# A change to a kernel

A Trainium2 kernel in Tile for eight cores. Each change is traced through the code before it is run; then its result is given, and at the end why.

## The reference

~~~python
import jax, jax.numpy as jnp
from jax import lax
import numpy as np
D_MODEL = 2048
BATCH = 1
SEQ = 256
DEPTH = 1
HEAD_DIM = 128
N_HEADS_TOTAL = D_MODEL // HEAD_DIM
NA_HEADS = N_HEADS_TOTAL // 2
GQA_HEADS = N_HEADS_TOTAL - NA_HEADS
GQA_KV_HEADS = max(1, GQA_HEADS // 4)
NA_WIDTH = NA_HEADS * HEAD_DIM
GQA_WIDTH = GQA_HEADS * HEAD_DIM
GQA_KV_WIDTH = GQA_KV_HEADS * HEAD_DIM
MIX_WIDTH = NA_WIDTH + GQA_WIDTH
IN_PROJ_WIDTH = 3 * NA_WIDTH + GQA_WIDTH + 2 * GQA_KV_WIDTH
GRID_W = 64
NA_KH_MAX = 8
NA_KW = 16
Q_BLOCK = 128
ROPE_THETA = 10000.0
D_FF = ((8 * D_MODEL // 3) + 255) // 256 * 256
CONV_W = 3
EPS = 1e-6
kernel_name = "hybrid_natten_gqa_convffn_encoder"
def rms_norm(x, g):
    xf = x.astype(jnp.float32)
    y = xf * lax.rsqrt(jnp.mean(xf * xf, axis=-1, keepdims=True) + EPS)
    return (y * g.astype(jnp.float32)).astype(x.dtype)
def neighbourhood_attention(q, k, v, rpb):
    B, S, H, Dh = q.shape
    rows = S // GRID_W
    kh = min(NA_KH_MAX, rows)
    qg = q.reshape(B, rows, GRID_W, H, Dh)
    kg = k.reshape(B, rows, GRID_W, H, Dh)
    vg = v.reshape(B, rows, GRID_W, H, Dh)
    r = jnp.arange(rows)
    row_start = jnp.clip(r - kh // 2, 0, rows - kh)
    row_idx = row_start[:, None] + jnp.arange(kh)[None, :]
    c = jnp.arange(GRID_W)
    col_start = jnp.clip(c - NA_KW // 2, 0, GRID_W - NA_KW)
    col_in = (c[None, :] >= col_start[:, None]) & (c[None, :] < col_start[:, None] + NA_KW)
    k_rows = kg[:, row_idx]
    v_rows = vg[:, row_idx]
    scores = jnp.einsum('brqhd,brikhd->bhrqik', qg, k_rows).astype(jnp.float32) * (HEAD_DIM ** -0.5)
    dr = row_idx - r[:, None] + (NA_KH_MAX - 1)
    dc = jnp.clip(c[None, :] - c[:, None], -(NA_KW - 1), NA_KW - 1) + (NA_KW - 1)
    bias = rpb.astype(jnp.float32)[:, dr[:, None, :, None], dc[None, :, None, :]]
    bias = jnp.where(col_in[:, None, :], bias, -jnp.inf)
    scores = scores + bias[None]
    p = jax.nn.softmax(scores.reshape(B, H, rows, GRID_W, kh * GRID_W), axis=-1)
    p = p.reshape(B, H, rows, GRID_W, kh, GRID_W).astype(v.dtype)
    out = jnp.einsum('bhrqik,brikhd->brqhd', p, v_rows)
    return out.reshape(B, S, H, Dh)
def axial_rope_tables(S):
    t = jnp.arange(S)
    row = (t // GRID_W).astype(jnp.float32)
    col = (t % GRID_W).astype(jnp.float32)
    axis_dim = HEAD_DIM // 2
    inv_freq = 1.0 / (ROPE_THETA ** (jnp.arange(0, axis_dim, 2, dtype=jnp.float32) / axis_dim))
    ang = jnp.concatenate([row[:, None] * inv_freq[None, :], col[:, None] * inv_freq[None, :]], axis=-1)
    return jnp.cos(ang), jnp.sin(ang)
def apply_rope(x, cos, sin):
    xf = x.astype(jnp.float32).reshape(*x.shape[:-1], HEAD_DIM // 2, 2)
    x0, x1 = xf[..., 0], xf[..., 1]
    cb = cos[None, :, None, :]
    sb = sin[None, :, None, :]
    out = jnp.stack([x0 * cb - x1 * sb, x0 * sb + x1 * cb], axis=-1)
    return out.reshape(x.shape).astype(x.dtype)
def gqa_attention(q, k, v):
    B, S, Hq, Dh = q.shape
    Hkv = k.shape[2]
    g = Hq // Hkv
    nb = S // Q_BLOCK
    qb = q.reshape(B, nb, Q_BLOCK, Hkv, g, Dh).transpose(1, 0, 2, 3, 4, 5)
    def block(qi):
        s = jnp.einsum('bqkgd,bskd->bkgqs', qi, k).astype(jnp.float32) * (HEAD_DIM ** -0.5)
        p = jax.nn.softmax(s, axis=-1).astype(v.dtype)
        return jnp.einsum('bkgqs,bskd->bqkgd', p, v)
    o = lax.map(block, qb)
    return o.transpose(1, 0, 2, 3, 4, 5).reshape(B, S, Hq, Dh)
def depthwise_conv_centred(u, w, b):
    C = u.shape[-1]
    y = lax.conv_general_dilated(
        u, w[:, None, :].astype(u.dtype), window_strides=(1,),
        padding=[(CONV_W // 2, CONV_W // 2)],
        dimension_numbers=('NWC', 'WIO', 'NWC'), feature_group_count=C)
    return y + b.astype(u.dtype)
def hybrid_layer(x, ln1_g, w_in, na_rpb, q_norm_g, k_norm_g, na_out_g, gqa_out_g,
                 w_out, ln2_g, w_up, conv_w, conv_b, w_down, cos, sin):
    B, S, _ = x.shape
    h = rms_norm(x, ln1_g)
    proj = h @ w_in
    o1 = NA_WIDTH
    o2 = o1 + NA_WIDTH
    o3 = o2 + NA_WIDTH
    o4 = o3 + GQA_WIDTH
    o5 = o4 + GQA_KV_WIDTH
    na_q = proj[..., :o1].reshape(B, S, NA_HEADS, HEAD_DIM)
    na_k = proj[..., o1:o2].reshape(B, S, NA_HEADS, HEAD_DIM)
    na_v = proj[..., o2:o3].reshape(B, S, NA_HEADS, HEAD_DIM)
    g_q = proj[..., o3:o4].reshape(B, S, GQA_HEADS, HEAD_DIM)
    g_k = proj[..., o4:o5].reshape(B, S, GQA_KV_HEADS, HEAD_DIM)
    g_v = proj[..., o5:].reshape(B, S, GQA_KV_HEADS, HEAD_DIM)
    na_o = neighbourhood_attention(na_q, na_k, na_v, na_rpb).reshape(B, S, NA_WIDTH)
    g_q = apply_rope(rms_norm(g_q, q_norm_g), cos, sin)
    g_k = apply_rope(rms_norm(g_k, k_norm_g), cos, sin)
    gqa_o = gqa_attention(g_q, g_k, g_v).reshape(B, S, GQA_WIDTH)
    mixed = jnp.concatenate([rms_norm(na_o, na_out_g), rms_norm(gqa_o, gqa_out_g)], axis=-1)
    x = x + mixed @ w_out
    h2 = rms_norm(x, ln2_g)
    u = depthwise_conv_centred(h2 @ w_up, conv_w, conv_b)
    gate = u[..., :D_FF]
    val = u[..., D_FF:]
    x = x + (jax.nn.silu(gate) * val) @ w_down
    return x
def setup_float32(seed: int = 0) -> dict:
    key = jax.random.key(0)
    ks = jax.random.split(key, 16)
    f32 = jnp.float32
    def nrm(k, shape, scale):
        return jax.random.normal(k, shape, f32) * scale
    def gain(k, shape):
        return 1.0 + 0.02 * jax.random.normal(k, shape, f32)
    return {
        "x": jax.random.normal(ks[0], (BATCH, SEQ, D_MODEL), f32),
        "ln1_g": gain(ks[1], (DEPTH, D_MODEL)),
        "w_in": nrm(ks[2], (DEPTH, D_MODEL, IN_PROJ_WIDTH), D_MODEL ** -0.5),
        "na_rpb": nrm(ks[3], (DEPTH, NA_HEADS, 2 * NA_KH_MAX - 1, 2 * NA_KW - 1), 0.1),
        "q_norm_g": gain(ks[4], (DEPTH, HEAD_DIM)),
        "k_norm_g": gain(ks[5], (DEPTH, HEAD_DIM)),
        "na_out_g": gain(ks[6], (DEPTH, NA_WIDTH)),
        "gqa_out_g": gain(ks[7], (DEPTH, GQA_WIDTH)),
        "w_out": nrm(ks[8], (DEPTH, MIX_WIDTH, D_MODEL), MIX_WIDTH ** -0.5),
        "ln2_g": gain(ks[9], (DEPTH, D_MODEL)),
        "w_up": nrm(ks[10], (DEPTH, D_MODEL, 2 * D_FF), D_MODEL ** -0.5),
        "conv_w": nrm(ks[11], (DEPTH, CONV_W, 2 * D_FF), CONV_W ** -0.5),
        "conv_b": nrm(ks[12], (DEPTH, 2 * D_FF), 0.02),
        "w_down": nrm(ks[13], (DEPTH, D_FF, D_MODEL), D_FF ** -0.5),
        "final_g": gain(ks[14], (D_MODEL,)),
    }
def reference_float32(x, ln1_g, w_in, na_rpb, q_norm_g, k_norm_g, na_out_g, gqa_out_g,
              w_out, ln2_g, w_up, conv_w, conv_b, w_down, final_g):
    S = x.shape[1]
    cos, sin = axial_rope_tables(S)
    for l in range(DEPTH):
        x = hybrid_layer(x, ln1_g[l], w_in[l], na_rpb[l], q_norm_g[l], k_norm_g[l],
                         na_out_g[l], gqa_out_g[l], w_out[l], ln2_g[l], w_up[l],
                         conv_w[l], conv_b[l], w_down[l], cos, sin)
    return rms_norm(x, final_g)
_drawn_inputs = setup_float32
def setup_float32(seed=0):
    import zlib
    import numpy as np
    out = dict(_drawn_inputs(seed))
    spreads = {}
    factors = {'q_norm_g': 5.338,
     'k_norm_g': 4.671,
     'na_out_g': 5.085,
     'gqa_out_g': 5.213,
     'ln2_g': 4.785,
     'conv_b': 5.165,
     'final_g': 2.792}
    for name, (base, spread) in spreads.items():
        noise = np.random.default_rng([zlib.crc32(name.encode()), seed]).standard_normal(out[name].shape)
        drawn = base * np.exp(spread * noise) if base else spread * noise
        out[name] = __import__('jax').numpy.asarray(drawn.astype(out[name].dtype))
    for name, factor in factors.items():
        out[name] = (out[name] * factor).astype(out[name].dtype)
    return out
def setup_inputs():
    return {k: jnp.asarray(v).astype(jnp.bfloat16) for k, v in setup_float32(0).items()}
def reference(**inputs):
    out = reference_float32(**{k: v.astype(jnp.float32) for k, v in inputs.items()})
    return jax.tree.map(lambda v: v.astype(jnp.bfloat16), out)
~~~

## The kernel

This version passes the check below. Parts that the changes do not touch are left out, as marked.

~~~python
import numpy as np
import ml_dtypes
from concourse import bass, mybir
from concourse.libnrt import PhysicalAddress, get_dma_mask_from_physical, logical_to_physical_core_id
AF = mybir.ActivationFunctionType
ALU = mybir.AluOpType
AX = mybir.AxisListType
BF = mybir.dt.bfloat16
FH = mybir.dt.float16
F32 = mybir.dt.float32
ET = mybir.EngineType
ALL8 = ("core_a", "core_b", "hbm")
COL8 = ("hbm", "core_a", "core_b")
D = 2048
EPS = 1e-6
SC = float(128 ** -0.5)
def input_shard_spec():
    return {
        "x": (None, None, "hbm"),
        "ln1_g": (None, "hbm"),
        "w_in": (None, "hbm", None),
        "na_rpb": (None, ALL8, None, None),
# ... lines 23 to 26 left out
        "w_down": (None, None, COL8),
        "final_g": (COL8,),
    }
def _tables():
    t = np.arange(256)
    row, col = (t // 64).astype(np.float32), (t % 64).astype(np.float32)
    inv = 1.0 / (np.float32(10000.0) ** (np.arange(0, 64, 2, dtype=np.float32) / 64))
    ang = np.concatenate([row[:, None] * inv[None], col[:, None] * inv[None]], -1)
    cos, sin = np.cos(ang), np.sin(ang)
    cs = np.stack([cos, sin], 1).reshape(2, 128, 2, 64).transpose(1, 0, 2, 3).reshape(128, 256)
    c = np.arange(64)
    st = np.clip(c - 8, 0, 48)
    inside = (c[None] >= st[:, None]) & (c[None] < st[:, None] + 16)
    mask = np.where(inside, 0.0, -1e30).astype(np.float32)
    mask = np.concatenate([mask[::-1], mask[::-1]], 0)
    flip = np.kron(np.eye(2), np.eye(64)[::-1])
    tab2 = np.concatenate([mask, flip], 1)
    return np.ascontiguousarray(cs.astype(np.float16)), np.ascontiguousarray(tab2.astype(ml_dtypes.bfloat16))
def kernel(tc, ins, outs):
    nc = tc.nc
    out = outs[0]
    PE, DV, AC, GP, SP = nc.tensor, nc.vector, nc.scalar, nc.gpsimd, nc.sync
    ident_d = nc.inline_tensor(np.eye(128, dtype=ml_dtypes.bfloat16), name="ident_c")
    tab_d, tab2_d = [nc.inline_tensor(a, name=f"tab_c{i}") for i, a in enumerate(_tables())]
    scr = nc.dram_tensor("rpb_scr", [15, 128], BF)
    with (
        tc.sbuf_pool(name="sb", bufs=1) as sb,
        tc.sbuf_pool(name="wk", bufs=2) as wk,
        tc.psum_pool(name="ps", bufs=1) as ps,
    ):
        def T(shape, dt, name, tag=None):
            return sb.tile(shape, dt, name=name, tag=tag or name)
        def acc(shape, dt=F32, bufs=5):
            return ps.tile(shape, dt, name="acc", tag="acc", bufs=bufs)
        def tpt(shape, dt=BF):
            return ps.tile(shape, dt, name="tp", tag="tp", bufs=2)
        ctx = tc.manual_schedule(engines={ET.PE, ET.Activation, ET.DVE, ET.Pool})
        ctx.__enter__()
        rp = T([15, 128], BF, "rp")
# ... lines 66 to 68 left out
        wm = ps.tile([128, 256], F32, name="wm", tag="wm", bufs=1)
        def warm(n):
            for _ in range(n):
                PE.matmul(wm[:], wz[:, 0:128], wz[:], start=True, stop=True)
        warm(15)
        xf = T([128, 2, 1024], BF, "xf")
        xv = ins["x"][0].rearrange("(t p) c -> p t c", p=128)
        ident = T([128, 128], BF, "ident")
        GP.dma_start(out=ident[:], in_=ident_d[:])
        tv = T([12, 128], BF, "tv")
        GP.dma_start(out=tv[0:8, :], in_=ins["ln1_g"][0].rearrange("(k p) -> k p", p=128))
        for e, t in ((SP, 0), (AC, 1)):
            e.dma_start(out=xf[:, t], in_=xv[:, t])
        AC.dma_start(out=rp[:, 48:79], in_=ins["na_rpb"][0, 0])
        AC.preload_act_table_set("natural_log_exp_and_others")
        pid = nc.sync.partition_id()
# ... lines 85 to 93 left out
        lsc = T([128, 1], F32, "lsc")
        DV.memset(lsc[:], float(np.log(SC)))
        win = T([128, 8, 1152], BF, "win", "big")
        wi = ins["w_in"][0].rearrange("(k p) c -> p k c", p=128)
        pr = pid // 2
        kv = pid // 4
        CH = ((0, 2), (2, 3), (5, 3))
        def load_in(c, w, ks, src):
            SP.dma_start(out=win[:, ks, c:c + w], in_=wi[:, ks, bass.ds(src, w)])
        tab = T([128, 256], FH, "tab")
        tab2 = T([128, 192], BF, "tab2")
        for k0, kn in CH:
            ks = slice(k0, k0 + kn)
            load_in(896, 256, ks, pr * 256 + 3072)
            load_in(768, 128, ks, kv * 128 + pr % 2 * 256 + 4096)
            if k0 == 2:
                SP.dma_start(out=tab[:], in_=tab_d[:])
        for i in range(2):
            for k0, kn in CH:
                load_in(i * 256, 256, slice(k0, k0 + kn), pr * 256 + i * 1024)
        SP.dma_start(out=tv[8:10, :], in_=ins["ln2_g"][0].rearrange("(k p) -> k p", p=128))
        SP.dma_start(out=tv[10:11, :], in_=ins["na_out_g"][:, :])
        SP.dma_start(out=tv[11:12, :], in_=ins["gqa_out_g"][:, :])
        gq1 = T([1, 256], BF, "gq1")
        GP.dma_start(out=gq1[:, 0:128], in_=ins["q_norm_g"][0:1, :])
        GP.dma_start(out=gq1[:, 128:256], in_=ins["k_norm_g"][0:1, :])
        ones_r = T([1, 128], BF, "ones_r")
        DV.memset(ones_r[:], 1.0)
        braw = T([128, 2, 4, 64], BF, "braw")
        identh = T([128, 128], FH, "identh")
        gqf = T([128, 2, 128], BF, "gqf")
        Ct = T([128, 2, 2, 128], FH, "Ct")
        St = T([128, 2, 2, 128], FH, "St")
        def gloads():
            GP.dma_start(out=scr[:, :], in_=rp[:])
        def bloads(gate):
            DV.tensor_copy(tab2[:, 0:1], gate)
            DV.tensor_copy(braw[:, 0, :, 0], gate.broadcast_to([128, 4]))
            SP.dma_start(out=tab2[:], in_=tab2_d[:])
            brow(SP, 0)
        def brow(eng, qb):
            for r in range(2):
                src = bass.AP(tensor=scr, offset=(7 - 2 * qb - r) * 128, ap=[[1, 64], [128, 4], [1, 64]])
                eng.dma_start(out=braw[64 * r:64 * r + 64, qb], in_=src)
        cst = tab[:].rearrange("p (t a c) -> p t a c", t=2, a=2)
        gqn = T([128, 2, 128], BF, "gqn")
        gn_ = gqn[:].rearrange("p q (i two) -> p q i two", two=2)
        gv_ = gqf[:].rearrange("p q (i two) -> p q i two", two=2)
        def ctable():
            for t in range(2):
                cv = Ct[:, t].rearrange("p q (i two) -> p q i two", two=2)
                for e in range(2):
                    GP.tensor_tensor(out=cv[:, :, :, e], in0=cst[:, t, 0].unsqueeze(1).broadcast_to([128, 2, 64]), in1=gv_[:, :, :, e], op=ALU.mult)
        def stable():
            for t in range(2):
                sv = St[:, t].rearrange("p q (i two) -> p q i two", two=2)
                for e in range(2):
                    DV.tensor_tensor(out=sv[:, :, :, e], in0=cst[:, t, 1].unsqueeze(1).broadcast_to([128, 2, 64]), in1=(gn_, gv_)[e][:, :, :, 1 - e], op=ALU.mult)
        wout = T([128, 16, 256], BF, "wout")
        wo = ins["w_out"][0].rearrange("(k p) c -> p k c", p=128)
        wup = T([128, 16, 1408], BF, "wup")
        wtl = T([128, 16, 128], BF, "wtl")
        wu = ins["w_up"][0].rearrange("(k p) c -> p k c", p=128)
        cw = T([8, 704], BF, "cw")
        cwi, cbi = ins["conv_w"][0], ins["conv_b"]
        fg = T([128, 256], BF, "fg")
        small = []
        for h in range(2):
            small.append((cw[h * 4:h * 4 + 3, :], cwi[:, bass.ds(pid * 704 + h * 5632, 704)]))
            small.append((cw[h * 4 + 3:h * 4 + 4, :], cbi[0:1, bass.ds(pid * 704 + h * 5632, 704)]))
        def load_up(part, ks, n=4, hs=(0, 1)):
            c0, cn = ((0, 256), (256, 448))[part]
            for k in range(*ks, n):
                for h in hs:
                    SP.dma_start(out=wup[:, k:k + n, h * 704 + c0:h * 704 + c0 + cn], in_=wu[:, k:k + n, bass.ds(pid * 704 + h * 5632 + c0, cn)])
# ... lines 169 to 171 left out
        rx = T([128, 4, 2, 128], FH, "rx")
# ... lines 173 to 185 left out
        with tc.collective(replica_groups=G8, sems=26, shared_outs=[t[:] for t in shared]) as cc:
            sems = list(cc.sems)
            def bcast(dst, src, s, pat="R p f -> S p R f"):
                return cc.remote_dma_broadcast_einops(dst, src, remote_sem=s, repeat=pat)
            def psend(*moves):
                s = sems.pop(0)
                for arm in tc.SwitchCoreId([ET.Pool], n=128):
                    for dst, src, d in moves:
                        p = logical_to_physical_core_id(arm.logical ^ d, 0, trn_type="TRN2")
                        pa = PhysicalAddress.from_phys(p)
                        cc.remote_dma(dst, src, remote_sem=s, pid=pa.pnc, routing_id=pa.rid,
                                      dma_engine_mask=get_dma_mask_from_physical(arm.pa.phys, p))
                cc.wait_inc(s, 16 * len(moves), acquire=[m[0] for m in moves])
            def rstd(dst, mean):
                AC.activation(out=dst, in_=mean, func=AF.Ln, bias=eps[:])
                AC.activation(out=dst, in_=dst, func=AF.Exp, scale=-0.5)
# ... lines 202 to 213 left out
            def htrans(k2):
                tp = tpt([128, 2, 256])
                for kk in range(2):
                    k = 2 * k2 + kk
                    for t in range(2):
                        PE.transpose(tp[:, kk, t * 128:(t + 1) * 128], xf[:, t, k * 128:(k + 1) * 128], ident[:])
                for kk in range(2):
                    k = 2 * k2 + kk
                    if k2 % 2:
                        AC.activation(out=hT[:, k], in_=tp[:, kk], func=AF.Copy, scale=vec[:, k:k + 1])
                    else:
                        DV.tensor_scalar(out=hT[:, k], in0=tp[:, kk], scalar1=vec[:, k:k + 1], scalar2=None, op0=ALU.mult)
            gps = acc([128, 256])
            G = [acc([128, 384]) for _ in range(2)]
            Qa, Ka = [acc([128, 2, 256]) for _ in range(2)]
            def proj_g(ks, ts=(0, 1)):
                for k in ks:
                    for t in ts:
                        PE.matmul(G[t][:], hT[:, k, t * 128:(t + 1) * 128], win[:, k, 768:1152], start=k == 0, stop=False)
            def proj_v(ks):
                for k in ks:
                    for t in range(2):
                        PE.matmul(VN[:, t], hT[:, k, t * 128:(t + 1) * 128], win[:, k, 512:768], start=k == 0 and t == 0, stop=k == 7 and t == 1)
            def proj_qk(i, ks):
                A = (Qa, Ka)[i]
                for k in ks:
                    for hh in range(2):
                        c0 = i * 256 + hh * 128
                        PE.matmul(A[:, hh], win[:, k, c0:c0 + 128], hT[:, k], start=k == 0 and hh == 0, stop=k == 7 and hh == 1)
            htrans(0)
            htrans(1)
            warm(1)
            proj_g((0,))
            PE.matmul(gps[:], ones_r[:], gq1[:], start=True, stop=True)
            htrans(2)
            AC.activation(out=gqf[:].rearrange("p a c -> p (a c)"), in_=gps[:], func=AF.Copy)
            AC.activation(out=gqn[:].rearrange("p a c -> p (a c)"), in_=gps[:], func=AF.Copy, scale=-1.0)
            proj_g((1,))
            VN = acc([128, 2, 256])
            htrans(3)
            proj_g((2, 3))
            ssa = T([128, 2], F32, "ssa")
            DV.tensor_tensor(out=ssa[:], in0=rs[:], in1=ssq1[:], op=ALU.add)
            r1 = T([128, 2], F32, "r1")
            rstd(r1[:], ssa[:])
            def rowdiag(r, name):
                hi = T([128, 2], BF, name + "h")
                DV.tensor_copy(hi[:], r[:])
                hf = T([128, 2, 2], F32, name + "hf")
                DV.tensor_copy(hf[:, 0], hi[:])
                DV.tensor_tensor(out=hf[:, 1], in0=r[:], in1=hf[:, 0], op=ALU.subtract)
                dg = T([128, 2, 2, 128], BF, name + "d", "dg")
                for i in range(2):
                    for t in range(2):
                        DV.tensor_scalar(out=dg[:, i, t], in0=ident[:], scalar1=hf[:, i, t:t + 1], scalar2=None, op0=ALU.mult)
                return dg
            def rowmm(dg):
                rbp = tpt([128, 256], F32)
                for i in range(2):
                    PE.matmul(rbp[:], ones_k[:], dg[:, i].rearrange("p t f -> p (t f)"), start=i == 0, stop=i == 1)
                return rbp
            def rowcast(r, name):
                rbp = rowmm(rowdiag(r, name))
                rb = T([128, 256], F32, name)
                DV.tensor_copy(rb[:], rbp[:])
                return rb
            ctable()
            stable()
            proj_g((4,))
            r1d = rowdiag(r1, "r1b")
            for c0, cn in ((128, 256), (0, 128)):
                for t in range(2):
                    for k in range(5, 8):
                        PE.matmul(G[t][:, c0:c0 + cn], hT[:, k, t * 128:(t + 1) * 128], win[:, k, 768 + c0:768 + c0 + cn], start=False, stop=k == 7 and c0 == 0)
            r1p = rowmm(r1d)
            s_g = T([128, 2, 128], FH, "s_g")
            o_g = T([128, 2, 128], FH, "o_g")
            s_v = T([128, 2, 128], FH, "s_v")
            o_v = T([128, 2, 128], FH, "o_v")
            o_qk = T([128, 2, 256], FH, "o_qk")
            s_qk = T([128, 2, 256], FH, "s_qk")
            ha, hv = pid_a % 2, pid_v % 2
            def evac(t, o, i):
                if t == 0:
                    AC.activation(out=o, in_=i, func=AF.Copy, scale=r1[:, 0:1])
                else:
                    DV.tensor_scalar(out=o, in0=i, scalar1=r1[:, 1:2], scalar2=None, op0=ALU.mult)
            for t in range(2):
                evac(t, s_g[:, t], G[t][:, bass.ds((1 - (ha, hv)[t]) * 128 + 128, 128)])
                evac(t, rx[:, 0, t], G[t][:, 0:128])
            psend((rx[:, 1], rx[:, 0], 1), (rx[:, 2], rx[:, 0], 2), (rx[:, 3], rx[:, 0], 3), (rgq[:], s_g[:], 1))
            DV.tensor_copy(win[:, 0:8:4, 512], s_g[:, :, 0])
            for t in range(2):
                evac(t, o_g[:, t], G[t][:, bass.ds((ha, hv)[t] * 128 + 128, 128)])
            for k0 in (0, 4):
                load_in(512, 256, slice(k0, k0 + 4), pr * 256 + 2048)
            bloads(s_g[:, 1, 0:1])
            DV.tensor_copy(wout[:, 0:16:2, 0], s_g[:, 1, 0:8])
            for k0 in (8, 10, 12, 14, 0, 2, 4, 6):
                SP.dma_start(out=wout[:, k0:k0 + 2], in_=wo[:, k0:k0 + 2])
            xo = T([128, 2, 256], BF, "xo")
            DV.tensor_copy(xo[:, :, 0], s_g[:, :, 0])
            r1b = T([128, 256], F32, "r1b")
            DV.tensor_copy(r1b[:], r1p[:])
            SP.dma_start(out=xo[:], in_=xv[:, :, bass.ds(pr * 256, 256)])
            proj_qk(0, range(8))
            proj_qk(1, range(6))
            qk_flat = [A[:].rearrange("p h c -> p (h c)") for A in (Qa, Ka)]
            def part_qk(i):
                DV.scalar_tensor_tensor(out=s_qk[:, i], in0=qk_flat[i][:, bass.ds((1 - hv) * 256, 256)], scalar=SC if i == 0 else 1.0, in1=r1b[:], op0=ALU.mult, op1=ALU.mult)
            def own_qk(i):
                DV.scalar_tensor_tensor(out=o_qk[:, i], in0=qk_flat[i][:, bass.ds(hv * 256, 256)], scalar=SC if i == 0 else 1.0, in1=r1b[:], op0=ALU.mult, op1=ALU.mult)
            def send_v():
                for t in range(2):
                    AC.activation(out=s_v[:, t], in_=VN[:, t, bass.ds((1 - ha) * 128, 128)], func=AF.Copy, scale=r1[:, t:t + 1])
                psend((rvv[:], s_v[:], 1))
            def own_v():
                for t in range(2):
                    AC.activation(out=o_v[:, t], in_=VN[:, t, bass.ds(ha * 128, 128)], func=AF.Copy, scale=r1[:, t:t + 1])
            rxf = rx[:].rearrange("p d t c -> p (d t c)")
            av, ap_ = pid_v // 2 % 2, pid_p // 2 % 2
            xg = T([128, 2, 2, 128], FH, "xg")
# ... lines 336 to 347 left out
            P = [[T([128, 256], FH, f"P{g}{qb}") for qb in range(2)] for g in range(2)]
            PT = [[T([128, 256], FH, f"PT{g}{kb}") for kb in range(2)] for g in range(2)]
            S = [[None] * 2 for g in range(2)]
            O = [None] * 2
# ... lines 352 to 354 left out
            def gtrans(q):
                tp = tpt([128, 256], F32 if q else FH)
                for t in range(2):
                    if q:
                        PE.matmul(tp[:, t * 128:(t + 1) * 128], gr[:, t, 1], dgk[:, t], start=True, stop=True)
                    else:
                        PE.transpose(tp[:, t * 128:(t + 1) * 128], gr[:, t, 0], identh[:])
                return tp
            def scores(g, qbs=None):
                for qb in (range(2) if g else (qbs,)):
                    if g:
                        S[g][qb] = acc([128, 256])
                    PE.matmul(S[g][qb][:], qkT[g][:, 0, qb * 128:(qb + 1) * 128], qkT[g][:, 1], start=g == 1, stop=True)
            def sbias(qb):
                S[0][qb] = acc([128, 256])
                sv = S[0][qb][:].rearrange("p (a b) -> p a b", a=4)
                PE.matmul(S[0][qb][:], tab2[:, 64:192], braw[:, qb].rearrange("p a b -> p (a b)"), start=True, stop=False)
                PE.matmul(sv, tab2[:, 64:192], tab2[:, 0:64].unsqueeze(1).broadcast_to([128, 4, 64]), start=False, stop=False)
            def sexp(g, qb):
                AC.activation(out=P[g][qb][:], in_=S[g][qb][:], func=AF.Exp, bias=nm[g][qb][:], scale=rg[:, 0, qb:qb + 1] if g else 1.0, accum_out=sm[g][qb][:])
            def snorm(g):
                for qb in range(2):
                    DV.reciprocal(out=sm[g][qb][:], in_=sm[g][qb][:])
                    pnorm(g, qb)
            def snorm0(qb):
                DV.reciprocal(out=sm[0][qb][:], in_=sm[0][qb][:])
                pnorm(0, qb)
            def pnorm(g, qb):
                DV.tensor_scalar(out=P[g][qb][:], in0=P[g][qb][:], scalar1=sm[g][qb][:], scalar2=None, op0=ALU.mult)
            def ptrans(g):
                for kb in range(2):
                    pt = tpt([128, 256], FH)
                    for qb in range(2):
                        PE.transpose(pt[:, qb * 128:(qb + 1) * 128], P[g][qb][:, kb * 128:(kb + 1) * 128], identh[:])
                    if kb > g:
                        AC.activation(out=PT[g][kb][:], in_=pt[:], func=AF.Copy)
                    else:
                        DV.tensor_copy(PT[g][kb][:], pt[:])
            def pv(g):
                for kb in range(2):
                    PE.matmul(O[g][:], vs[:, g, kb], PT[g][kb][:], start=kb == 0, stop=kb == 1)
            def omul(g, t):
                ts = slice(t * 128, (t + 1) * 128)
                if g:
                    AC.activation(out=om[g][:, ts], in_=O[g][:, ts], func=AF.Copy, scale=vec2[:, 10 + g:11 + g])
                else:
                    DV.tensor_scalar(out=om[g][:, ts], in0=O[g][:, ts], scalar1=vec2[:, 10 + g:11 + g], scalar2=None, op0=ALU.mult)
            def osend(g, t):
                cc.wait_inc(s1[g][t], bcast(e_a[g][:, t], om[g][:, t * 128:(t + 1) * 128], s1[g][t]), acquire=[e_a[g][:, t]])
            def ossq(g):
                sq = T([128, 256], BF, f"sq{g}")
                AC.activation(out=sq[:], in_=O[g][:], func=AF.Square)
                return sq
            def ssend(g, sq):
                for t in range(2):
                    PE.matmul(ssp[:, g, t:t + 1], sq[:, t * 128:(t + 1) * 128], ones_b[:], start=True, stop=True)
                AC.activation(out=ssl[g][:], in_=ssp[:, g], func=AF.Copy)
                ss = sems.pop(0)
                cc.wait_inc(ss, bcast(e_sa[g][:], ssl[g][:], ss), acquire=[e_sa[g][:]])
            def rx2(a, h):
                return rxf[:, bass.ds(a * 512 + h * 256, 256)].rearrange("p (t c) -> p t c", t=2)
            DV.tensor_tensor(out=xg[:, :, 1], in0=rx2(av, 0), in1=rx2(av, 1), op=ALU.add)
            DV.tensor_tensor(out=xg[:, :, 0], in0=o_g[:], in1=rgq[:], op=ALU.add)
            def qksq(q):
                for t in range(2):
                    AC.activation(out=sq_j[:], in_=xg[:, t, q], func=AF.Square, scale=SC, accum_out=ssg[:, q, t:t + 1])
            def qkrstd(q):
                AC.activation(out=rg[:, q], in_=ssg[:, q], func=AF.Ln, bias=eps[:])
                if q:
                    AC.activation(out=rg[:, q], in_=rg[:, q], func=AF.Exp, scale=-0.5)
                else:
                    AC.activation(out=rg[:, q], in_=rg[:, q], func=AF.Exp, scale=-0.5, bias=lsc[:])
            qksq(1)
            qkrstd(1)
            qksq(0)
            xgp = xg[:].rearrange("p a b (i two) -> p (a b) i two", two=2)
            stp = St[:].rearrange("p a b (i two) -> p (a b) i two", two=2)
            m2p = m2[:].rearrange("p a b (i two) -> p (a b) i two", two=2)
            GP.tensor_tensor(out=m2p[:, :, :, 1], in0=xgp[:, :, :, 0], in1=stp[:, :, :, 1], op=ALU.mult)
            DV.tensor_tensor(out=m1[:], in0=xg[:], in1=Ct[:], op=ALU.mult)
            DV.tensor_tensor(out=m2p[:, :, :, 0], in0=xgp[:, :, :, 1], in1=stp[:, :, :, 0], op=ALU.mult)
            DV.tensor_tensor(out=gr[:], in0=m1[:], in1=m2[:], op=ALU.add)
            for t in range(2):
                DV.tensor_scalar(out=dgk[:, t], in0=identh[:], scalar1=rg[:, 1, t:t + 1], scalar2=None, op0=ALU.mult)
            GP.tensor_tensor(out=vs[:, 1], in0=rx2(1 - ap_, 0), in1=rx2(1 - ap_, 1), op=ALU.add)
            brow(GP, 1)
            for q in range(2):
                tq = gtrans(q)
                AC.activation(out=qkT[1][:, q], in_=tq[:], func=AF.Copy)
            qkrstd(0)
            proj_qk(1, range(6, 8))
            scores(1)
            part_qk(0)
            own_qk(0)
            def gmul(qb):
                DV.tensor_tensor(out=nm[1][qb][:], in0=nm[1][qb][:], in1=rg[:, 0, qb:qb + 1], op=ALU.mult)
            def smax(g, qb):
                DV.tensor_reduce(out=nm[g][qb][:], in_=S[g][qb][:], axis=AX.X, op=ALU.max, negate=True)
            smax(1, 0)
            part_qk(1)
            psend((rqk[:], s_qk[:], 1))
            tvp = tpt([128, 12])
            PE.transpose(tvp[:], tv[:], ident[0:12, 0:12])
            proj_v(range(8))
            gmul(0)
            sexp(1, 0)
            smax(1, 1)
            own_qk(1)
            gmul(1)
            sexp(1, 1)
            vec2 = T([128, 12], F32, "vec2")
            DV.tensor_copy(vec2[:], tvp[:])
            DV.tensor_tensor(out=qkT[0][:], in0=o_qk[:], in1=rqk[:], op=ALU.add)
            GP.tensor_copy(wup[:, 0, 0:1408:704], qkT[0][:, 0, 0:2])
            GP.tensor_copy(cw[:, 0:1], qkT[0][0:8, 0, 0:1])
            load_up(0, (0, 4))
            for o, i in small:
                SP.dma_start(out=o, in_=i)
            send_v()
            own_v()
# ... lines 475 to 506 left out
            def orstd(g):
                sst = T([128, 2], F32, f"sst{g}")
                DV.tensor_reduce(out=sst[:], in_=e_sa[g][:].rearrange("p r f -> p f r"), axis=AX.X, op=ALU.add)
                rstd(ro[g][:], sst[:])
# ... lines 511 to 513 left out
            t1 = [T([128, 256], F32, f"t1{t}") for t in range(2)]
            def outp(t, ks=range(8)):
                for k in ks:
                    PE.matmul(Pg[t][:], e_gq[:, t, k], wout[:, 8 + k], start=k == 0, stop=k == 7)
            def t1calc(t):
                DV.scalar_tensor_tensor(out=t1[t][:], in0=Pg[t][:], scalar=ro[1][:, t:t + 1], in1=xo[:, t], op0=ALU.mult, op1=ALU.add)
# ... lines 520 to 532 left out
            xT = [T([128, 2, 128], BF, f"xT{t}") for t in range(2)]
            def outg(t, ks):
                for k in ks:
                    PE.matmul(Pn[t][:], e_na[:, t, k], wout[:, k], start=k == 0, stop=k == 7)
            def send_x(t):
                for c in range(2):
                    tp = tpt([128, 128])
                    PE.transpose(tp[:], xmb[t][:, c * 128:(c + 1) * 128], ident[:])
                    if c == 0:
                        AC.activation(out=xT[t][:, 0], in_=tp[:], func=AF.Copy, scale=vec2[:, 8:9])
                    else:
                        DV.tensor_scalar(out=xT[t][:, 1], in0=tp[:], scalar1=vec2[:, 9:10], scalar2=None, op0=ALU.mult)
                    cc.wait_inc(sx[t][c], bcast(e_x[:, t, c], xT[t][:, c], sx[t][c]), acquire=[e_x[:, t, c]])
            outp(1, range(5))
            outg(0, range(8))
            DV.scalar_tensor_tensor(out=xmb[0][:], in0=Pn[0][:], scalar=ro[0][:, 0:1], in1=t1[0][:], op0=ALU.mult, op1=ALU.add)
            outp(1, range(5, 8))
            t1calc(1)
            outg(1, range(3))
            send_x(0)
            outg(1, range(3, 8))
            DV.scalar_tensor_tensor(out=xmb[1][:], in0=Pn[1][:], scalar=ro[0][:, 1:2], in1=t1[1][:], op0=ALU.mult, op1=ALU.add)
            warm(3)
            send_x(1)
            GP.tensor_copy(wup[:, 8, 704:706], xT[1][:, 0, 0:2])
            for h in range(2):
                GP.tensor_copy(wup[:, 12, h * 704:h * 704 + 2], xT[1][:, h, 0:2])
                GP.tensor_copy(wup[:, 0:16:2, h * 704 + 256], xT[1][:, h, 0:8])
            load_up(0, (8, 12), 4, (1,))
            load_up(0, (12, 16))
            load_up(1, (0, 16), 2)
            wdn = T([128, 8, 6, 256], BF, "wdn", "big")
            GP.tensor_copy(wdn[:, :, :, 0].rearrange("p r j -> p (r j)"), xT[1][:].rearrange("p c f -> p (c f)")[:, 0:48])
            wd = ins["w_down"][0].rearrange("(r c) n -> c r n", c=704)
            for j in range(5):
                for r in range(0, 8, 2):
                    SP.dma_start(out=wdn[:, r:r + 2, j, :], in_=wd[j * 128:(j + 1) * 128, r:r + 2])
            GP.tensor_copy(fg[:, 0:1], xT[1][:, 0, 0:1])
            SP.dma_start(out=fg[:], in_=ins["final_g"][:].unsqueeze(0).broadcast_to([128, 256]))
            for h in range(2):
                SP.dma_start(out=wdn[h * 64:h * 64 + 64, 0:4, 5, :], in_=wd[640:704, h::2])
            for t in range(2):
                DV.scalar_tensor_tensor(out=xm[:, t], in0=Pn[t][:], scalar=ro[0][:, t:t + 1], in1=t1[t][:], op0=ALU.mult, op1=ALU.add)
                AC.activation(out=junk[:, t, 0:256], in_=xm[:, t], func=AF.Square, scale=D ** -0.5, accum_out=s2l[:, t:t + 1])
            xlo = T([128, 256], BF, "xlo")
            ss2 = sems.pop(0)
            cc.wait_inc(ss2, bcast(e_s2[:], s2l[:], ss2), acquire=[e_s2[:]])
            DV.tensor_tensor(out=xlo[:], in0=xm[:, 1], in1=xmb[1][:], op=ALU.subtract)
            tg = [[T([128, 258], BF, f"tg{i}{h}") for h in range(2)] for i in range(2)]
            for z in tg[0] + tg[1]:
                DV.memset(z[:], 0.0)
            def up(js, ks):
                for k in ks:
                    q = k // 2
                    for j in js:
                        for h in range(2 if j < 5 else 1):
                            l = wup[:, k, h * 704 + j * 128:h * 704 + (j + 1) * 128] if j < 5 else wtl[:, k]
                            PE.matmul(U[j][:, h], l, e_x[:, :, k % 2, (q % 4) * 2 + q // 4], start=k == 0 and h == 0, stop=k == 15 and (h == 1 or j == 5))
            zy = [None] * 6
            def conv_a(j):
                nh = 2 if j < 5 else 1
                z = tg[j % 2]
                y = [wk.tile([128, 256], BF, name=f"y{h}") for h in range(nh)]
                w = [[cvw[:, j, h * 4 + q:h * 4 + q + 1] for q in range(4)] for h in range(nh)]
                for h in range(nh):
                    DV.tensor_tensor(out=z[h][:, 1:257], in0=U[j][:, h], in1=r2b[:], op=ALU.mult)
                    AC.activation(out=y[h][:], in_=z[h][:, 1:257], func=AF.Identity, scale=w[h][1], bias=w[h][3])
                zy[j] = (z, y, w)
            def conv_b(j):
                nh = 2 if j < 5 else 1
                z, y, w = zy[j]
                x0 = [wk.tile([128, 256], BF, name=f"x{h}") for h in range(nh)]
                for h in range(nh):
                    AC.activation(out=x0[h][:], in_=z[h][:, 0:256], func=AF.Copy, scale=w[h][0])
                    DV.scalar_tensor_tensor(out=y[h][:], in0=z[h][:, 2:258], scalar=w[h][2], in1=y[h][:], op0=ALU.mult, op1=ALU.add)
                zy[j] = (y, x0)
            def conv_c(j):
# ... lines 610 to 613 left out
                s = wk.tile([128, 256], BF, name="s")
# ... lines 615 to 622 left out
            def gsend(j):
                sj = sems.pop(0)
                eg = e_gv[j][0:128 if j < 5 else 64]
                cc.wait_inc(sj, bcast(eg, gv[j][:], sj), acquire=[eg])
            U = [None] * 6
# ... lines 628 to 676 left out
            Dp = [[acc([128, 256])], [acc([128, 128]) for _ in range(2)]]
            def dmm(t, l, r, start=False, stop=False):
                n = 256 // len(Dp[t])
                for i, d in enumerate(Dp[t]):
                    PE.matmul(d[:], l, r[:, i * n:(i + 1) * n], start=start, stop=stop)
            def down(t, js, stop=False):
                for j in js:
                    for r in range(8 if j < 5 else 4):
                        rr = r if j < 5 else 2 * r
                        dmm(t, e_gv[j][:, rr, t * 128:(t + 1) * 128], wdn[:, r, j], start=t + j + r == 0, stop=stop and j == js[-1] and r == (7 if j < 5 else 3))
# ... lines 687 to 700 left out
            def fsum(t):
                ss = sems.pop(0)
                cc.wait_inc(ss, bcast(e_s3[t][:], s3l[t][:], ss), acquire=[e_s3[t][:]])
            def frstd(t):
                s3 = T([128, 1], F32, f"s3{t}")
                DV.tensor_reduce(out=s3[:], in_=e_s3[t][:].rearrange("p r f -> p (r f)"), axis=AX.X, op=ALU.add)
                rstd(r3[t][:], s3[:])
            def finish(t, p0, p1):
                ps_ = slice(p0, p1)
                src = e_o[t][ps_].rearrange("p (q h) f -> p h q f", h=2)
                sc = r3[t][ps_]
                AC.activation(out=of[t][ps_, 6:8], in_=src[:, 1, 2:4], func=AF.Copy, scale=sc)
                DV.tensor_scalar(out=of[t][ps_, 0:4], in0=src[:, 0], scalar1=sc, scalar2=None, op0=ALU.mult)
                DV.tensor_scalar(out=of[t][ps_, 4:6], in0=src[:, 1, 0:2], scalar1=sc, scalar2=None, op0=ALU.mult)
                (AC if p0 else SP).dma_start(out=out[0, t * 128 + p0:t * 128 + p1, :], in_=of[t][ps_].rearrange("p q f -> p (q f)"))
# ... lines 716 to 735 left out
~~~

## The check

Each version is built for the chip and then run in the instruction-level simulator with its race detector on. The run must end, and the outputs must be finite and agree with the reference within bounds. A version can fail by a data race, a semaphore race, a deadlock, NaN or inf, wrong values, a read of memory that it has not written, or a refusal by the build. The simulator fills memory that was never written with NaN and refuses most reads of bytes that still belong to an earlier tile. Tile gives a tile its slot at its first write; tiles of one tag take their slots in the order in which the code first writes them, while other ready work may be reordered; a deadlock over slots is found when the kernel is built. The race detector takes semaphore waits and drains, with what follows from them, as order. Queue order serves between TensorE's matmuls and transposes, except in the row-tile case below; on another engine it does not order a compute instruction's write after an earlier compute instruction's read, whatever the distance. It also counts as data races, when nothing orders them, two engines on one PSUM bank and 32-partition quadrant, reads included; two matmuls from different row tiles of one tiling mode into one bank and quadrant; and two Pool instructions in which different Q7 cores both read or both write the same 16 partitions, the cores being counted from each operand's start partition. A wait on an engine's compute instruction covers its earlier compute instructions. Most reads of SBUF or PSUM bytes last written under another tensor's name are refused, padding included.

## Change 1, to the kernel above

~~~diff
--- before.py
+++ after.py
@@ -38,9 +38,8 @@
     st = np.clip(c - 8, 0, 48)
     inside = (c[None] >= st[:, None]) & (c[None] < st[:, None] + 16)
     mask = np.where(inside, 0.0, -1e30).astype(np.float32)
-    mask = np.concatenate([mask[::-1], mask[::-1]], 0)
-    flip = np.kron(np.eye(2), np.eye(64)[::-1])
-    tab2 = np.concatenate([mask, flip], 1)
+    z = np.zeros((64, 64))
+    tab2 = np.concatenate([mask[::-1], z, np.eye(64)[::-1], z], 1)
     return np.ascontiguousarray(cs.astype(np.float16)), np.ascontiguousarray(tab2.astype(ml_dtypes.bfloat16))
 def kernel(tc, ins, outs):
     nc = tc.nc
@@ -101,7 +100,7 @@
         def load_in(c, w, ks, src):
             SP.dma_start(out=win[:, ks, c:c + w], in_=wi[:, ks, bass.ds(src, w)])
         tab = T([128, 256], FH, "tab")
-        tab2 = T([128, 192], BF, "tab2")
+        tb = T([64, 11, 64], BF, "tb")
         for k0, kn in CH:
             ks = slice(k0, k0 + kn)
             load_in(896, 256, ks, pr * 256 + 3072)
@@ -111,15 +110,17 @@
         for i in range(2):
             for k0, kn in CH:
                 load_in(i * 256, 256, slice(k0, k0 + kn), pr * 256 + i * 1024)
+        load_in(512, 256, slice(0, 2), pr * 256 + 2048)
         SP.dma_start(out=tv[8:10, :], in_=ins["ln2_g"][0].rearrange("(k p) -> k p", p=128))
         SP.dma_start(out=tv[10:11, :], in_=ins["na_out_g"][:, :])
         SP.dma_start(out=tv[11:12, :], in_=ins["gqa_out_g"][:, :])
         gq1 = T([1, 256], BF, "gq1")
         GP.dma_start(out=gq1[:, 0:128], in_=ins["q_norm_g"][0:1, :])
         GP.dma_start(out=gq1[:, 128:256], in_=ins["k_norm_g"][0:1, :])
+        fgr = T([1, 256], BF, "fgr")
+        SP.dma_start(out=fgr[:], in_=ins["final_g"][:].unsqueeze(0))
         ones_r = T([1, 128], BF, "ones_r")
         DV.memset(ones_r[:], 1.0)
-        braw = T([128, 2, 4, 64], BF, "braw")
         identh = T([128, 128], FH, "identh")
         gqf = T([128, 2, 128], BF, "gqf")
         Ct = T([128, 2, 2, 128], FH, "Ct")
@@ -127,14 +128,9 @@
         def gloads():
             GP.dma_start(out=scr[:, :], in_=rp[:])
         def bloads(gate):
-            DV.tensor_copy(tab2[:, 0:1], gate)
-            DV.tensor_copy(braw[:, 0, :, 0], gate.broadcast_to([128, 4]))
-            SP.dma_start(out=tab2[:], in_=tab2_d[:])
-            brow(SP, 0)
-        def brow(eng, qb):
-            for r in range(2):
-                src = bass.AP(tensor=scr, offset=(7 - 2 * qb - r) * 128, ap=[[1, 64], [128, 4], [1, 64]])
-                eng.dma_start(out=braw[64 * r:64 * r + 64, qb], in_=src)
+            DV.tensor_copy(tb[:, 0:8:7, 0], gate)
+            SP.dma_start(out=tb[:, 7:11].rearrange("p a b -> p (a b)"), in_=tab2_d[:])
+            SP.dma_start(out=tb[:, 0:7], in_=bass.AP(tensor=scr, offset=4 * 128, ap=[[1, 64], [128, 7], [1, 64]]))
         cst = tab[:].rearrange("p (t a c) -> p t a c", t=2, a=2)
         gqn = T([128, 2, 128], BF, "gqn")
         gn_ = gqn[:].rearrange("p q (i two) -> p q i two", two=2)
@@ -256,12 +252,14 @@
             DV.tensor_tensor(out=ssa[:], in0=rs[:], in1=ssq1[:], op=ALU.add)
             r1 = T([128, 2], F32, "r1")
             rstd(r1[:], ssa[:])
-            def rowdiag(r, name):
+            def rowsplit(r, name):
                 hi = T([128, 2], BF, name + "h")
                 DV.tensor_copy(hi[:], r[:])
                 hf = T([128, 2, 2], F32, name + "hf")
                 DV.tensor_copy(hf[:, 0], hi[:])
                 DV.tensor_tensor(out=hf[:, 1], in0=r[:], in1=hf[:, 0], op=ALU.subtract)
+                return hf
+            def rowdiag(hf, name):
                 dg = T([128, 2, 2, 128], BF, name + "d", "dg")
                 for i in range(2):
                     for t in range(2):
@@ -273,19 +271,18 @@
                     PE.matmul(rbp[:], ones_k[:], dg[:, i].rearrange("p t f -> p (t f)"), start=i == 0, stop=i == 1)
                 return rbp
             def rowcast(r, name):
-                rbp = rowmm(rowdiag(r, name))
+                rbp = rowmm(rowdiag(rowsplit(r, name), name))
                 rb = T([128, 256], F32, name)
                 DV.tensor_copy(rb[:], rbp[:])
                 return rb
             ctable()
             stable()
             proj_g((4,))
-            r1d = rowdiag(r1, "r1b")
+            r1s = rowsplit(r1, "r1b")
             for c0, cn in ((128, 256), (0, 128)):
                 for t in range(2):
                     for k in range(5, 8):
                         PE.matmul(G[t][:, c0:c0 + cn], hT[:, k, t * 128:(t + 1) * 128], win[:, k, 768 + c0:768 + c0 + cn], start=False, stop=k == 7 and c0 == 0)
-            r1p = rowmm(r1d)
             s_g = T([128, 2, 128], FH, "s_g")
             o_g = T([128, 2, 128], FH, "o_g")
             s_v = T([128, 2, 128], FH, "s_v")
@@ -299,24 +296,28 @@
                 else:
                     DV.tensor_scalar(out=o, in0=i, scalar1=r1[:, 1:2], scalar2=None, op0=ALU.mult)
             for t in range(2):
+                evac(t, rx[:, 0, t], G[t][:, 0:128])
                 evac(t, s_g[:, t], G[t][:, bass.ds((1 - (ha, hv)[t]) * 128 + 128, 128)])
-                evac(t, rx[:, 0, t], G[t][:, 0:128])
             psend((rx[:, 1], rx[:, 0], 1), (rx[:, 2], rx[:, 0], 2), (rx[:, 3], rx[:, 0], 3), (rgq[:], s_g[:], 1))
-            DV.tensor_copy(win[:, 0:8:4, 512], s_g[:, :, 0])
-            for t in range(2):
-                evac(t, o_g[:, t], G[t][:, bass.ds((ha, hv)[t] * 128 + 128, 128)])
-            for k0 in (0, 4):
-                load_in(512, 256, slice(k0, k0 + 4), pr * 256 + 2048)
-            bloads(s_g[:, 1, 0:1])
-            DV.tensor_copy(wout[:, 0:16:2, 0], s_g[:, 1, 0:8])
-            for k0 in (8, 10, 12, 14, 0, 2, 4, 6):
-                SP.dma_start(out=wout[:, k0:k0 + 2], in_=wo[:, k0:k0 + 2])
+            DV.tensor_copy(win[:, 2:8:3, 512], s_g[:, :, 0])
+            evac(0, o_g[:, 0], G[0][:, bass.ds(ha * 128 + 128, 128)])
+            for k0 in (2, 5):
+                load_in(512, 256, slice(k0, k0 + 3), pr * 256 + 2048)
+            bloads(s_g[0:64, 1, 0:2])
+            DV.tensor_copy(wout[:, 8:16:2, 0], s_g[:, 1, 0:4])
+            DV.tensor_copy(wout[:, 0, 0:1], s_g[:, 1, 0:1])
+            def load_out(ks):
+                for k0 in ks:
+                    SP.dma_start(out=wout[:, k0:k0 + 2], in_=wo[:, k0:k0 + 2])
+            load_out((8, 10, 12, 14, 0))
             xo = T([128, 2, 256], BF, "xo")
-            DV.tensor_copy(xo[:, :, 0], s_g[:, :, 0])
+            r1d = rowdiag(r1s, "r1b")
+            evac(1, o_g[:, 1], G[1][:, bass.ds(hv * 128 + 128, 128)])
             r1b = T([128, 256], F32, "r1b")
-            DV.tensor_copy(r1b[:], r1p[:])
-            SP.dma_start(out=xo[:], in_=xv[:, :, bass.ds(pr * 256, 256)])
-            proj_qk(0, range(8))
+            proj_qk(0, range(6))
+            r1p = rowmm(r1d)
+            AC.activation(out=r1b[:], in_=r1p[:], func=AF.Copy)
+            proj_qk(0, range(6, 8))
             proj_qk(1, range(6))
             qk_flat = [A[:].rearrange("p h c -> p (h c)") for A in (Qa, Ka)]
             def part_qk(i):
@@ -367,9 +368,9 @@
                     PE.matmul(S[g][qb][:], qkT[g][:, 0, qb * 128:(qb + 1) * 128], qkT[g][:, 1], start=g == 1, stop=True)
             def sbias(qb):
                 S[0][qb] = acc([128, 256])
-                sv = S[0][qb][:].rearrange("p (a b) -> p a b", a=4)
-                PE.matmul(S[0][qb][:], tab2[:, 64:192], braw[:, qb].rearrange("p a b -> p (a b)"), start=True, stop=False)
-                PE.matmul(sv, tab2[:, 64:192], tab2[:, 0:64].unsqueeze(1).broadcast_to([128, 4, 64]), start=False, stop=False)
+                for r in range(2):
+                    m = 3 - 2 * qb - r
+                    PE.matmul(S[0][qb][:], tbf[:, 512 - 64 * r:640 - 64 * r], tbf[:, m * 64:m * 64 + 256], start=r == 0, stop=False)
             def sexp(g, qb):
                 AC.activation(out=P[g][qb][:], in_=S[g][qb][:], func=AF.Exp, bias=nm[g][qb][:], scale=rg[:, 0, qb:qb + 1] if g else 1.0, accum_out=sm[g][qb][:])
             def snorm(g):
@@ -437,7 +438,8 @@
             for t in range(2):
                 DV.tensor_scalar(out=dgk[:, t], in0=identh[:], scalar1=rg[:, 1, t:t + 1], scalar2=None, op0=ALU.mult)
             GP.tensor_tensor(out=vs[:, 1], in0=rx2(1 - ap_, 0), in1=rx2(1 - ap_, 1), op=ALU.add)
-            brow(GP, 1)
+            tbf = tb[:].rearrange("p a b -> p (a b)")
+            GP.tensor_tensor(out=tb[:, 0:7], in0=tb[:, 0:7], in1=tb[:, 7:8].broadcast_to([64, 7, 64]), op=ALU.add)
             for q in range(2):
                 tq = gtrans(q)
                 AC.activation(out=qkT[1][:, q], in_=tq[:], func=AF.Copy)
@@ -453,6 +455,10 @@
             smax(1, 0)
             part_qk(1)
             psend((rqk[:], s_qk[:], 1))
+            DV.tensor_copy(wout[:, 2:8:2, 0], s_qk[:, 1, 0:3])
+            DV.tensor_copy(xo[:, :, 0], s_qk[:, 1, 0:2])
+            load_out((2, 4, 6))
+            SP.dma_start(out=xo[:], in_=xv[:, :, bass.ds(pr * 256, 256)])
             tvp = tpt([128, 12])
             PE.transpose(tvp[:], tv[:], ident[0:12, 0:12])
             proj_v(range(8))
@@ -567,13 +573,14 @@
             for j in range(5):
                 for r in range(0, 8, 2):
                     SP.dma_start(out=wdn[:, r:r + 2, j, :], in_=wd[j * 128:(j + 1) * 128, r:r + 2])
-            GP.tensor_copy(fg[:, 0:1], xT[1][:, 0, 0:1])
-            SP.dma_start(out=fg[:], in_=ins["final_g"][:].unsqueeze(0).broadcast_to([128, 256]))
+            fgp = ps.tile([128, 256], F32, name="fgp", tag="wm", bufs=1)
+            PE.matmul(fgp[:], ones_r[:], fgr[:], start=True, stop=True)
             for h in range(2):
                 SP.dma_start(out=wdn[h * 64:h * 64 + 64, 0:4, 5, :], in_=wd[640:704, h::2])
             for t in range(2):
                 DV.scalar_tensor_tensor(out=xm[:, t], in0=Pn[t][:], scalar=ro[0][:, t:t + 1], in1=t1[t][:], op0=ALU.mult, op1=ALU.add)
                 AC.activation(out=junk[:, t, 0:256], in_=xm[:, t], func=AF.Square, scale=D ** -0.5, accum_out=s2l[:, t:t + 1])
+            AC.activation(out=fg[:], in_=fgp[:], func=AF.Copy)
             xlo = T([128, 256], BF, "xlo")
             ss2 = sems.pop(0)
             cc.wait_inc(ss2, bcast(e_s2[:], s2l[:], ss2), acquire=[e_s2[:]])
~~~

### Trace

1. The hunks, in order:
- `_tables`: `tab2` becomes `[64, 256]` = reversed mask, zeros, flip, zeros.
- Tile `tab2` is replaced by `tb` `[64, 11, 64]` BF, 1408 bytes per partition.
- `win` columns 512:768 for k 0:2 load early; `fgr` `[1, 256]` is loaded; `braw` goes.
- `bloads` gates and loads `tb`; `brow` goes.
- `rowdiag` splits into `rowsplit` and `rowdiag`; `rowmm` moves later.
- `evac` order, gates on `win`, `wout`, `xo`, and `r1b` (now on ScalarE) change.
- `sbias` uses two matmuls with K=64 over `tbf`.
- GpSimd adds the mask slot into slots 0:7 in place of `brow(GP, 1)`.
- The later `wout` and `xo` loads are gated by `s_qk`.
- `fg` is made by a matmul into `fgp` (PSUM tag `wm`) plus a ScalarE copy.

2. Table contents. `tab2 = np.concatenate([mask[::-1], z, np.eye(64)[::-1], z], 1)` gives columns 0:64 mask, 64:128 zero, 128:192 flip, 192:256 zero. The DMA goes to `tb[:, 7:11]`, flattened `[64, 256]`, so the shapes match. The slots are therefore 7 = mask (flat 448:512), 8 = zero (512:576), 9 = flip (576:640), 10 = zero (640:704). These numbers matter in step 8.

3. Bias load. `offset=4 * 128, ap=[[1, 64], [128, 7], [1, 64]]` reaches at most 512 + 63 + 768 + 63 = 1406, inside the 15·128 = 1920 elements of `scr`. Slot i holds row 4 + i of the relative bias. The old offset was row 7 − 2qb − r, and the new `m = 3 - 2 * qb - r` names row 4 + m = 7 − 2qb − r, the same. For qb=0, r=0, m=3, columns 192:448 are slots 3..6. For qb=1, r=1, m=0, slots 0..3. The row choice is right. The contents of `rp` outside columns 48:79 are partly left out.

4. Gate shapes. `tb[:, 0:8:7, 0]` picks slots 0 and 7, `[64, 2]`, and `s_g[0:64, 1, 0:2]` is `[64, 2]`. The gate elements are overwritten by the two DMAs, which write-after-write tracking orders. `win[:, 2:8:3, 512]` picks k = 2 and 5, two columns against `s_g[:, :, 0]`. `wout[:, 8:16:2, 0]` has 4, matching `s_g[:, 1, 0:4]`; `wout[:, 2:8:2, 0]` has 3, matching `s_qk[:, 1, 0:3]`; `xo[:, :, 0]` has 2. The early k 0:2 load together with k0 = 2 and 5 covers k 0..7 once. `load_out((8, 10, 12, 14, 0))` plus `(2, 4, 6)` covers all 16 rows of `wout`. Nothing is left unloaded.

5. `rowsplit`/`rowdiag`/`rowmm`. Could PE wait for ever at `r1p = rowmm(r1d)`? It needs `r1d`, written by VectorE after `r1s`, which needs only `r1`. The `evac` calls before it need `G`, finished by PE earlier than `proj_qk(0, range(6))`. `psend` does not wait on anything from `rowmm`. The `tp` slot is released by `AC.activation(out=r1b[:], in_=r1p[:], func=AF.Copy)`, which stands before the ScalarE work that depends on the receives of `rx` and `rgq`. `r1b` is written before `part_qk(0)` reads it. No cycle shows.

6. The `acc` rotation. `G[1]` is now released by the later `evac(1, o_g[:, 1], ...)` on VectorE, still ahead of `scores(1)`, whose tiles need released slots. That VectorE instruction reads only `G[1]` and `r1`, so the slot comes free.

7. GpSimd add: `GP.tensor_tensor(out=tb[:, 0:7], in0=tb[:, 0:7], in1=tb[:, 7:8].broadcast_to([64, 7, 64]), op=ALU.add)`. All operands are SBUF and start at partition 0; each output element sits exactly on its own input. Its reads follow both `tb` DMAs through tracked dependencies. The previous waits of `brow(GP, 1)` go with its target `braw`; PE now waits for this add instead. After it, slots 0:7 hold finite bias, or about −1e30 outside the window; slot 7 still holds 0 and −1e30. The mask must be per key column after the flip: partition p is query column 63 − p, and `mask[::-1]` matches that.

8. `sbias`, by hand. `lhsT` is `tbf[:, 512 - 64 * r:640 - 64 * r]`. The Trainium skill's TensorE page says a matmul computes `lhsT.T @ rhs`, so column c of `lhsT` makes output partition c.
- r=0: 512:640 = slots 8 and 9 = [zero, flip]. Output partitions 0:64 get 0 and 64:128 get flipped row 7 − 2qb.
- r=1: 448:576 = slots 7 and 8 = [mask, zero]. Output partitions 0:64 get maskᵀ times the masked biases, and 64:128 get 0.

What was wanted? The old `flip = np.kron(np.eye(2), np.eye(64)[::-1])` put block r on partitions 64r:64r+64. For that, r=0 requires [flip, zero], flat 576:704, and r=1 requires [zero, flip], flat 512:640. The windows used lie one 64-column slot too low; slot 10 is never read at all. The suspicion is not closed by any printed line, since `tbf` is simply `tb` flattened.

9. Magnitude for r=1. Take output column m of the mask window and key column n, both with masked entries. The sum over k contains `mask[k, m] * tb[k, n]`. Each column of the mask is −1e30 for many k, because a window admits 16 of 64 key columns. Pick m=0, n=63: `col_start` is 0 for c ≤ 8, so key 0 is outside for every c ≥ 9, and key 63 is outside for every c below 56. For c = 20 both entries are about −1e30, and the product is 1e60, above the fp32 maximum of about 3.4e38. The PSUM element becomes +inf. Rows with m near any other column have such pairs as well.

10. What follows. `scores(0, qb)` adds a finite product with `start=g == 1`, so False for g=0, and the +inf stays. `smax(0, qb)` would give a negated maximum of −inf, and `sexp(0, qb)` computes exp(inf − inf), which is NaN; the sum and the normalisation carry it on. The call sites of these for g=0 are partly left out, yet `sexp` and `pv` as printed have no clamp. Even without overflow, partitions 0:64 would lack their bias.

11. Legality of the two matmuls: K=64, M=128, N=256, bf16, both starting at partition 0, all finite columns within 704. Their row tile starts at 0, as does that of the following K=128 score matmul, so different row tiles do not meet there. `start=r == 0` opens the group once. The build has nothing to refuse in these operands, and the values come out as step 9 has them.

12. `fgp` and `fg`. K=1 matmul of `ones_r` `[1, 128]` and `fgr` `[1, 256]` fills `[128, 256]` F32, 1 KiB, within one bank. `fgr` is written by an ungated early DMA under that name. `fgp` takes the `wm` slot, so every `warm` must precede it; the last printed one, `warm(3)`, does. Whether a `warm` stands in the left-out lines cannot be read here. The copy into `fg` covers all 256 columns.

13. Weighing. The loads, gates, moved evacuations and the GpSimd add hold. The fault in step 8 lies on every schedule and every core: the flip window starts one slot low, so the mask itself serves as a stationary operand against masked data. It overflows to inf in PSUM, then gives NaN in the neighbourhood softmax. A deadlock over tag `wm` is only conceivable from unseen lines. The forecast is a failure through inf or NaN.

Verdict before the run: it produces NaN or inf (chance of passing: 3 in 100).

### Result

The version produced NaN or inf.

~~~text
concourse.bass_interp.WorkerFailure: Worker process crashed during simulation: 3 (exit code 1), 4 (exit code 1)
Worker 3 raised bass_rust.NonfiniteError: unnamed has 16384 nonfinite elements, 50%
(The other workers' errors are in this exception's `raised`, and on stderr.)
~~~

## Trying a fix

Step 8 found it, and step 9 its overflow. The 16384 nonfinite elements, 50%, are partitions 0:64 of a `[128, 256]` product. A repair must raise `512 - 64 * r:640 - 64 * r` by 64; `m` and the table stay right.

~~~diff
--- before.py
+++ after.py
@@ -371,5 +371,5 @@
                 for r in range(2):
                     m = 3 - 2 * qb - r
-                    PE.matmul(S[0][qb][:], tbf[:, 512 - 64 * r:640 - 64 * r], tbf[:, m * 64:m * 64 + 256], start=r == 0, stop=False)
+                    PE.matmul(S[0][qb][:], tbf[:, 576 - 64 * r:704 - 64 * r], tbf[:, m * 64:m * 64 + 256], start=r == 0, stop=False)
             def sexp(g, qb):
                 AC.activation(out=P[g][qb][:], in_=S[g][qb][:], func=AF.Exp, bias=nm[g][qb][:], scale=rg[:, 0, qb:qb + 1] if g else 1.0, accum_out=sm[g][qb][:])
~~~

The windows become 576:704, flip then zero, and 512:640, zero then flip. Each output half receives its own flipped bias row, and zero times −1e30 adds nothing. Column 704 is the exact end of `tb`. No space or count changes. The build already passed, so a slot deadlock over `wm` is excluded. A race or wrong value later in the run, hidden by the early stop, remains the main risk, and it looks small. Chance of passing: 91 in 100.

The patched version passed the check.

The run confirms that windows one slot higher, 576:704 and 512:640, pass the whole check; the patched version was not run on a chip. This cures the fault and gives up no part of the change and no overlap. The printed code shows no second place to mend. "are partitions 0:64" is an inference: the message calls its operand "unnamed", and only the count fits. The try guessed at no left-out lines.

## Why change 1 failed

The Trainium skill's TensorE page gives the rule: a matmul computes `lhsT.T @ rhs`, so each stationary column makes one output partition. Before the change, `tab2[:, 64:192]` held only the block-diagonal flip, and the mask came in as a moving operand of its own.

A key is admitted by at most 24 queries, so any two keys share at least 64 − 48 = 16 that exclude both; every element of the half overflows.

On a chip the same operands would give wrong scores in both halves, so a run there is harmed (not run).

The trace in hindsight. The forecast was right. Step 8 decided it by placing both windows one 64-column slot low, and step 9 gave the overflow.

Step 9 showed the overflow for one pair and only asserted it for the rest. Step 10's softmax chain rests partly on left-out call sites. Step 12's doubt about unseen `warm` calls on tag `wm` is settled for the build and simulator, since the patched version keeps `fgp`.

To carry over. When several constant blocks are packed into one tile and matmul operands become sliding windows over it, write out which block each window covers for every loop index. Check too that no window brings large mask constants into the stationary operand against already masked data.
